# A change to a kernel

A Trainium2 kernel in raw Bass. Each change is traced through the code before it is run; then its result is given, and at the end why.

## The inputs

From the reference program:

~~~python
D_MODEL = 1024
BATCH = 1
SEQ = 256
DEPTH = 2
EPS = 1e-6
PLE_DIM = 256
N_BRANCHES = 4
CONV_CH = 512
CONV_K = 31
SSM_HEADS = 8
SSM_HEAD_DIM = 64
SSM_INNER = SSM_HEADS * SSM_HEAD_DIM
SSM_GROUPS = 2
SSM_STATE = 64
SSM_CONV = 5
SSM_CONV_CH = SSM_INNER + 2 * SSM_GROUPS * SSM_STATE
SSM_CHUNK = 128
ATT_PATTERNS = ((128, 1), (512, 4), (2048, 16))
ATT_GROUPS = len(ATT_PATTERNS)
ATT_HEADS = 8
ATT_HEAD_DIM = 64
ATT_WIDTH = ATT_HEADS * ATT_HEAD_DIM
REL_BUCKETS = 32
REL_MAX_DIST = 1024
FNET_GROUPS = 4
FNET_GROUP_DIM = 128
FNET_WIDTH = FNET_GROUPS * FNET_GROUP_DIM
FFN_DIM = 2816
N_EXPERTS = 8
TOP_K = 2
EXPERT_DIM = 3584
ATT_IN_COLS = 3 * ATT_GROUPS * ATT_WIDTH
CONV_IN_COLS = 2 * CONV_CH
SSM_IN_COLS = SSM_INNER + SSM_CONV_CH + 2 * SSM_HEADS
FNET_IN_COLS = FNET_WIDTH
OFF_CONV = ATT_IN_COLS
OFF_SSM = OFF_CONV + CONV_IN_COLS
OFF_FNET = OFF_SSM + SSM_IN_COLS
IN_COLS = OFF_FNET + FNET_IN_COLS
kernel_name = 'hybrid_parallel_mixer_encoder'
~~~

The reference program's inputs, by name, type and shape:

~~~text
x: float32 [1, 256, 1024]
p: float32 [2, 1, 256, 256]
rel_bias: float32 [32, 24]
norm_mix: float32 [2, 1024]
w_in: float32 [2, 1024, 7440]
conv_dw: float32 [2, 31, 512]
conv_dw_b: float32 [2, 512]
conv_ln_g: float32 [2, 512]
conv_ln_b: float32 [2, 512]
conv_out: float32 [2, 512, 1024]
ssm_conv_w: float32 [2, 5, 768]
ssm_conv_b: float32 [2, 768]
ssm_a_log: float32 [2, 2, 8]
ssm_dt_bias: float32 [2, 2, 8]
ssm_d: float32 [2, 8]
ssm_norm: float32 [2, 512]
ssm_out: float32 [2, 512, 1024]
attn_out: float32 [2, 512, 1024]
fnet_out: float32 [2, 512, 1024]
w_gate: float32 [2, 4, 1024, 1024]
b_gate: float32 [2, 4, 1024]
w_out: float32 [2, 1024, 1024]
norm_ffn: float32 [2, 1024]
ffn_w1: float32 [1, 1024, 2816]
ffn_w3: float32 [1, 1024, 2816]
ffn_w2: float32 [1, 2816, 1024]
moe_router: float32 [1, 1024, 8]
moe_w1: float32 [1, 8, 1024, 3584]
moe_w3: float32 [1, 8, 1024, 3584]
moe_w2: float32 [1, 8, 3584, 1024]
ple_gate: float32 [2, 1024, 1024]
ple_proj: float32 [2, 256, 1024]
final_norm: float32 [1024]
~~~

## The kernel

This version passes the check below. Parts that the changes do not touch are left out, as marked.

~~~python
from contextlib import ExitStack
import math
import numpy as np
import concourse.bass as bass
from concourse import mybir
F32 = mybir.dt.float32
F32R = mybir.dt.float32r
I32 = mybir.dt.int32
U32 = mybir.dt.uint32
ACT = mybir.ActivationFunctionType
ALU = mybir.AluOpType
AX_X = mybir.AxisListType.X
P = 128
D_MODEL = 1024
SEQ = 256
DEPTH = 2
# ... lines 17 to 20 left out
SSM_HEADS, SSM_HEAD_DIM, SSM_GROUPS, SSM_STATE, SSM_CONV = 8, 64, 2, 64, 5
# ... lines 22 to 24 left out
ATT_GROUPS, ATT_HEADS, ATT_HEAD_DIM = 3, 8, 64
ATT_WIDTH = ATT_HEADS * ATT_HEAD_DIM
REL_BUCKETS, REL_MAX_DIST = 32, 1024
# ... lines 28 to 35 left out
KT = D_MODEL // P
TT = SEQ // P
CT = CONV_CH // P
XT = SSM_CONV_CH // P
# ... lines 40 to 45 left out
COLS = BLK // KT
# ... lines 47 to 56 left out
UNIT = BLK // 2
SLOTS = 6
# ... lines 59 to 63 left out
assert DENSE_UNITS % SLOTS == 0 and PASS_UNITS % SLOTS == 0
# ... lines 65 to 72 left out
PK = 0
# ... lines 74 to 76 left out
_CONSTS = (("ident", P), ("upto", P), ("from", P), ("before", P), ("ones", P), ("slots", P),
# ... lines 78 to 98 left out
def trunk_program(nc, x, wm, wd, we, wp, pk_in, cst_in, onehot, relb, out):
    ctx = ExitStack()
    with ctx:
        def sb(name, shape, dt=F32):
            return ctx.enter_context(nc.sbuf_tensor(name, shape, dt))
        def sem(name):
            return ctx.enter_context(nc.semaphore(name))
# ... lines 106 to 109 left out
        mix = sb("mix", [P, KT, SEQ])
        pk = sb("params_sb", [P, PK])
# ... lines 112 to 117 left out
        cnt = sb("cnt", [P, 4])
# ... lines 119 to 143 left out
        ybr = msb("ybr", [P, N_BRANCHES * CT, SEQ])
# ... lines 145 to 164 left out
        whi = sb("whi", [P, SLOTS, UNIT], F32R)
        wlo = sb("wlo", [P, SLOTS, UNIT], F32R)
# ... lines 167 to 184 left out
        onehot_sb = ybr_flat[0:REL_BUCKETS + 1, 0:n_oh].rearrange("p (g c) -> p g c", g=ATT_GROUPS)
# ... lines 186 to 188 left out
        def bank(b, lo=0, n=512):
            return ps[:, 512 * b + lo:512 * b + lo + n]
        def par(name, i=0, n=1):
            return pk[:, AT[name] + i:AT[name] + i + n]
        def con(name, i=0, n=P):
            return cst[:, CAT[name] + i:CAT[name] + i + n]
        s_loaded = [sem(f"ring_loaded{i}") for i in range(RING)]
        s_cst = sem("constants_loaded")
        s_x = sem("x_loaded")
        s_zero = sem("pads_zeroed")
        s_relT = sem("bias_rows_product")
        s_relL = sem("bias_inputs_loaded")
# ... lines 201 to 207 stand in the diff
        s_sd = sem("deviation_ready")
        s_rs = sem("rstd_ready")
        s_xn = sem("xn_ready")
        s_pj = sem("proj_tile_ready")
        s_pf = sem("proj_tile_copied")
        s_glu = sem("glu_ready")
        s_cvw = sem("conv_chain")
        s_xc = sem("ssm_conv_chain")
        s_xa = sem("ssm_conv_active")
        s_dtc = sem("dt_chain")
        s_dta = sem("dt_exp")
        s_lns = sem("ln_sum_ready")
# ... lines 220 to 299 left out
        def load_block(eng, j, src, used=None):
            if used is not None:
                eng.wait_ge(*used)
            eng.dma_start(ring[:, j % RING, :], src).then_inc(s_loaded[j % RING], 16)
        def skip_block(eng, j, used):
            if used is not None:
# ... lines 306 to 309 left out
                return s_pj, l * N_PROJ + (2 * j + 2 + (1 if j >= 9 else 0))
            if j < MIX_BLOCKS - LATE_BLOCKS:
                b, k = divmod(j - PROJ_BLOCKS, BRANCH_BLOCKS)
                return s_br, l * (N_BRANCHES * KT) + (b * KT + (2, 4, 4, 6, 8, 8)[k])
            return s_tl, l * LATE_UNITS + 2 * (j - (MIX_BLOCKS - LATE_BLOCKS) + 1)
        def split_used(block):
            return s_wl, 2 * block + (2 - 2 * RING)
        def ple_used(l, j):
            return s_pl, l * KT + (KT + (KT if j == PLE_BLOCKS - 1 else 2 * j + 2))
        def tile_w(j, half):
            return [ring[:, j % RING, k * COLS + half * P:k * COLS + half * P + P] for k in range(KT)]
        block = ctx.enter_context(nc.Block())
# ... lines 322 to 328 stand in the diff
                for j in range(PLE_BLOCKS, RING):
                    skip_block(sp, j, used(j))
            with sp.Fori(0, DEPTH) as l:
                for j in range(MIX_BLOCKS):
                    if j < PLE_BLOCKS:
                        used = ple_used(l - 1, j)
                    else:
                        used = mixer_used(l, j - RING) if j >= RING else None
                    load_block(sp, j, wm[l, j], used)
                for j in range(MIX_BLOCKS, MIX_ROUNDS * RING):
                    skip_block(sp, j, mixer_used(l, j - RING))
                def first_used(j):
                    at = MIX_ROUNDS * RING - RING + j
                    return mixer_used(l, at) if at < MIX_BLOCKS else None
                with sp.If(l < 1):
                    for j in range(RING):
                        load_block(sp, j, wd[j], first_used(j))
                    with sp.Fori(1, DENSE_CHUNKS // 2) as i:
                        for j in range(RING):
                            load_block(sp, j, wd[i * RING + j], split_used(i * RING + j))
                    for j in range(3):
                        load_block(sp, j, wd[DENSE_CHUNKS // 2 * RING + j], split_used(DENSE_BLOCKS - 3 + j))
                    for j in range(3, RING):
                        skip_block(sp, j, split_used(DENSE_BLOCKS - 3 + j))
                    load_ple(0, lambda j: split_used(DENSE_BLOCKS + 3 + j) if j < 3 else None)
                with sp.Else():
                    for j in range(RING):
                        load_block(sp, j, we[j], first_used(j))
                    def load_round(i, n):
                        for j in range(FIRST_BLOCKS, FIRST_BLOCKS + RING):
                            load_block(sp, j, we[i * RING + j], split_used(i * RING + (n * RING + DENSE_BLOCKS + j)))
                    for j in range(RING, RING + FIRST_BLOCKS):
                        load_block(sp, j, we[j], split_used(DENSE_BLOCKS + j))
                    with sp.Fori(1, N_EXPERTS * PASS_ROUNDS) as i:
                        load_round(i, 0)
                    def finish(n):
                        at = DENSE_BLOCKS + n * PASS_ROUNDS * RING
                        for j in range(FIRST_BLOCKS, RING):
                            skip_block(sp, j, split_used(at + j))
                        load_ple(1, lambda j: split_used(at + RING + j) if j < FIRST_BLOCKS else None)
                    sp.wait_ge(s_rr, 1)
                    n = sp.value_load(passes_sb[0:1, 0:1], min_val=N_EXPERTS, max_val=MAX_PASSES)
                    with sp.If(n > N_EXPERTS):
                        with sp.Fori(0, N_EXPERTS * PASS_ROUNDS) as i:
                            load_round(i, N_EXPERTS * PASS_ROUNDS)
                        finish(MAX_PASSES)
                    with sp.Else():
                        finish(N_EXPERTS)
            sp.wait_ge(s_xn, KT * (2 * DEPTH + 1))
            sp.dma_start(out, xn[:, :, :]).then_inc(s_out, 16)
            sp.wait_ge(s_out, 16)
        @block.tensor
        def _(pe):
            def chain(dst, lhs, rhs):
# ... lines 383 to 395 stand in the diff
                def room(t):
                    if t >= 4:
                        pe.wait_ge(s_pf, base + (t - 3))
                def feature_major(j, t):
                    wait_block(pe, r, j)
                    for half in range(2):
                        room(t + half)
                        m = chain(bank((t + half) % 4, 0, SEQ), tile_w(j, half), [xn[:, k, :] for k in range(KT)])
                        m.then_inc(s_pj, 1)
                def token_major(j, t):
                    wait_block(pe, r, j)
# ... lines 407 to 411 left out
                pe.wait_ge(s_xn, l * (2 * KT) + KT)
# ... lines 413 to 444 left out
            def fnet(l):
                pe.wait_ge(s_pf, l * N_PROJ + T_Q)
                for g in range(FNET_GROUPS):
                    if g >= 2:
                        pe.wait_ge(s_f1c, l * FNET_GROUPS + (g - 1))
                    for tt in range(TT):
                        m = pe.matmul(bank(4 + g % 2, tt * 2 * P, 2 * P), fu[:, g, tt * P:tt * P + P],
                                      con("dft_ch", 0, 2 * P), start=True, stop=True)
# ... lines 453 to 456 left out
            def fnet_tokens(l, g):
# ... lines 458 to 461 left out
                rhs = [con(name, tt * SEQ, SEQ) for name in ("dft_cos", "dft_sin") for tt in range(TT)]
                chain(bank(6 if g % 2 == 0 else 3, 0, SEQ), lhs, rhs).then_inc(s_f2, 1)
            def conv_norm(l, second):
# ... lines 465 to 468 left out
                chain(bank(7, second * SEQ, SEQ), [con("ones")] * CT, [cv[:, t, :] for t in range(CT)]).then_inc(s_lns, 1)
            def ssm_prep(l):
                pe.wait_ge(s_xa, l * XT + XT)
                pe.wait_ge(s_f1c, l * FNET_GROUPS + FNET_GROUPS)
                for tt in range(TT):
                    for c in range(CT):
                        m = pe.transpose(bank(4 + tt, c * P, P), xbc[:, c, tt * P:tt * P + P], con("ident"))
# ... lines 476 to 485 left out
            def ssm_heads(l):
                with pe.Fori(0, 2) as i:
# ... lines 488 to 490 left out
                    for step in range(2):
                        n = l * SSM_HEADS + i * 4 + 2 * step
                        for g in range(SSM_GROUPS):
                            pe.wait_ge(s_ua, n + (g + 1))
                            for part in range(4):
                                m = pe.matmul(bank(g, part * P, P), con("ones"), ua[:, g, part, :], start=True, stop=True)
# ... lines 497 to 507 left out
            def ssm_out(l):
                pe.wait_ge(s_yc, l * SSM_YC + SSM_YC)
                pe.wait_ge(s_pf, l * N_PROJ + N_PROJ)
                for c in range(CT):
                    for tt in range(TT):
                        m = pe.transpose(bank(4 + c // 2, (c % 2) * SEQ + tt * P, P), ys[:, tt, c * P:c * P + P],
                                         con("ident"))
                m.then_inc(s_yt, 1)
            def branch_tile(l, b, m_):
# ... lines 517 to 524 left out
                col = (m_ % 4) * P
                chain(bank(6 + m_ % 2, 0, SEQ),
                      [ring[:, out_j % RING, c * 512 + col:c * 512 + col + P] for c in range(CT)],
                      [ybr[:, b * CT + c, :] for c in range(CT)])
                chain(bank(6 + m_ % 2, SEQ, SEQ), tile_w(j, m_ % 2), [xn[:, k, :] for k in range(KT)]).then_inc(s_br, 1)
            def pair(l, i, half):
# ... lines 531 to 541 left out
                def transposes(u):
# ... lines 543 to 545 left out
                    for b in range(2 * ATT_GROUPS):
                        m = pe.transpose(bank(2 * (u % 2), b * P, P), sa[:, u % 2, b * P:b * P + P], con("ident"))
# ... lines 548 to 571 left out
            def attention(l):
# ... lines 573 to 579 left out
                for c in range(CT):
                    for tt in range(TT):
                        m = pe.transpose(bank(c // 2, (c % 2) * SEQ + tt * P, P), ao[:, tt, c * P:c * P + P],
                                         con("ident"))
                m.then_inc(s_ot, 1)
            def three(dst, lhs, rhs, first, last):
                pe.matmul(dst, lhs[0], rhs[0], start=first, stop=False, skip_group_check=True)
                pe.matmul(dst, lhs[0], rhs[1], start=False, stop=False, skip_group_check=True)
                return pe.matmul(dst, lhs[1], rhs[0], start=False, stop=last, skip_group_check=True)
            def both(hi, lo, *at):
                return hi[at], lo[at]
            def branches(l):
                with pe.Fori(HB, N_BRANCHES) as b:
                    units = l * LATE_UNITS + b * BRANCH_UNITS + (-HB * BRANCH_UNITS)
                    for m_ in range(KT):
# ... lines 595 to 599 left out
                        for u in range(2):
                            pe.wait_ge(s_tl, units + (first + u + 1))
                            for k in range(4 * u, 4 * u + 4):
                                if k % 2 == 0:
                                    pe.wait_ge(s_il, l * KT + (k // 2 + 1))
                                col = (k % 4) * COLS + (m_ % 2) * P
                                three(bank(4 + m_ % 4, SEQ, SEQ),
                                      both(whi, wlo, slice(None), (first + u) % SLOTS, slice(col, col + P)),
                                      both(xhi, xlo, slice(None), k), k == 0, k == KT - 1)
                        pe.wait_ge(s_yl2, l * HB + b + (1 - HB))
                        for c in range(CT):
                            at = m_ // 4 * 6 + 2 + c // 2
                            pe.wait_ge(s_tl, units + (at + 1))
                            col = (c % 2) * 512 + (m_ % 4) * P
                            m = three(bank(4 + m_ % 4, 0, SEQ), both(whi, wlo, slice(None), at % SLOTS, slice(col, col + P)),
                                      both(hhi, hlo, slice(None), c // 2, c % 2), c == 0, c == CT - 1)
                        m.then_inc(s_br, 1)
            def mix_out(l):
# ... lines 618 to 623 stand in the diff
                        for k in range(4 * u, 4 * u + 4):
# ... lines 625 to 633 stand in the diff
                        pe.wait_ge(s_hm, c)
                    for u in range(4):
                        pe.wait_ge(s_wl, units + (u + 1))
                        for k in (2 * u, 2 * u + 1):
                            if slot == 0 and c is None and k % 2 == 0:
                                pe.wait_ge(s_xl, u + 1)
                            for t in range(4):
                                col = (k % 2) * 512 + t * P
                                m = three(bank(t, 0, SEQ), both(whi, wlo, slice(None), (slot + u) % SLOTS,
                                                                slice(col, col + P)),
                                          both(xhi, xlo, slice(None), k), k == 0, k == KT - 1)
                        m.then_inc(s_wu, 1)
                def down(c, slot, units, par_, first=False, last=False):
                    pe.wait_ge(s_hl, c + 1)
                    for half in range(2):
                        pe.wait_ge(s_wl, units + (half + 1))
                        for m_ in range(KT):
                            m = three(bank(4 + m_ // 2, (m_ % 2) * SEQ, SEQ),
                                      both(whi, wlo, slice(None), (slot + half) % SLOTS, slice(m_ * P, m_ * P + P)),
                                      both(hhi, hlo, slice(None), par_, half),
# ... lines 654 to 666 left out
            def route():
                pe.wait_ge(s_xn, 4 * KT)
# ... lines 669 to 672 left out
                for tt in range(TT):
                    for k in range(KT):
                        m = pe.transpose(bank(2 * tt + k // 4, (k % 4) * P, P), xn[:, k, tt * P:tt * P + P], con("ident"))
# ... lines 676 to 678 left out
                chain(bank(5, 0, N_EXPERTS), [con("before")], [msk[:, 0, :]])
                chain(bank(5, N_EXPERTS, N_EXPERTS), [con("ones"), con("before")], [msk[:, 0, :], msk[:, 1, :]])
                chain(bank(5, 2 * N_EXPERTS, N_EXPERTS), [con("ones")] * 2,
                      [msk[:, 0, :], msk[:, 1, :]]).then_inc(s_rp, 1)
                pe.wait_ge(s_xqc, 4)
            def experts(passes):
# ... lines 685 to 687 left out
                def gather(n):
                    pe.wait_ge(s_gw, n + 1)
                    for k in range(KT):
                        m = chain(bank(6 + k // 4, (k % 4) * P, P),
                                  [mix[:, tt * 4 + k // 2, (k % 2) * P:(k % 2) * P + P] for tt in range(TT)],
# ... lines 693 to 695 left out
                def up_unit(cc, u, slot, units):
                    pe.wait_ge(s_wl, units + (u + 1))
                    for k in (2 * u, 2 * u + 1):
                        col = (k % 2) * 512
                        m = three(bank(cc % 2), both(xhi, xlo, slice(None), k, slice(0, P)),
                                  both(whi, wlo, slice(None), (slot + u) % SLOTS, slice(col, col + 512)),
# ... lines 702 to 709 left out
                for q in range(4):
                    pe.matmul(bank(4 + q // 2, (q % 2) * SEQ, SEQ), con("ident"), sca[:, :], start=True, stop=True)
# ... lines 712 to 715 left out
                with pe.Fori(0, n_p) as q:
                    c0 = q * EXP_CHUNKS + DENSE_CHUNKS
                    u0 = q * PASS_UNITS + (DENSE_UNITS + FIRST_UNITS)
                    def step(k, cc, between=None):
                        units = u0 + k * 6
                        pe.wait_ge(s_hm, c0 + k)
                        for u in range(4):
# ... lines 723 to 727 left out
                            if u == 1:
                                pe.wait_ge(s_hm, c0 + k + 1)
                                for half in range(2):
                                    m = pe.transpose(bank(2 + cc % 2, half * P, P), gt[:, 0, half * P:half * P + P],
                                                     con("ident"))
# ... lines 733 to 739 left out
                        for half in range(2):
                            pe.wait_ge(s_wl, units + (5 + half))
                            for col in range(0, D_MODEL, 512):
                                m = three(bank(4 + col // 512), both(hhi, hlo, slice(None), cc % 2, half, slice(0, P)),
                                          both(whi, wlo, slice(None), 2 + half, slice(col, col + 512)),
# ... lines 745 to 755 left out
                    with pe.Fori(2, EXP_CHUNKS // 2 - 1) as i:
                        for c in range(2):
                            step(i * 2 + c, 4 + c)
                    pe.wait_ge(s_ea, q * KT + (KT + 2))
                    for tt in range(TT):
                        m = pe.transpose(bank(6, tt * P, P), gatw[:, tt, :], con("ident"))
                    m.then_inc(s_st, 1)
                    step(EXP_CHUNKS - 2, EXP_CHUNKS - 2)
                    step(EXP_CHUNKS - 1, EXP_CHUNKS - 1)
                done = pe.snap(passes, min_val=N_EXPERTS, max_val=MAX_PASSES)
                pe.wait_ge(s_edc, done + 1)
                pe.wait_ge(s_stc, done + 1)
# ... lines 768 to 774 stand in the diff
                for m_ in range(KT):
                    if m_ % 2 == 0:
                        wait_block(pe, r, m_ // 2)
                    if m_ >= 2:
                        pe.wait_ge(s_pt, l * KT + (m_ - 1))
                    chain(bank(2 * (m_ % 2), 0, SEQ), [ring[:, 4, c * D_MODEL + m_ * P:c * D_MODEL + m_ * P + P]
                                                      for c in range(PLE_DIM // P)],
                          [par("p", c * SEQ, SEQ) for c in range(PLE_DIM // P)])
                    m = chain(bank(2 * (m_ % 2) + 1, 0, SEQ), tile_w(m_ // 2, m_ % 2), [h[:, k, :] for k in range(KT)])
                    m.then_inc(s_pl, 1)
            pe.sem_inc(s_pl, KT)
            pe.sem_inc(s_wu, SLOTS)
            pe.sem_inc(s_r, 2)
            pe.sem_inc(s_s, 1)
            passes = pe.alloc_register("passes_pe")
            pe.wait_ge(s_relL, 32)
            for g in range(ATT_GROUPS):
                m = pe.matmul(ps[0:ATT_HEADS, g * 512:g * 512 + 512],
                              relb_sb[:, g * ATT_HEADS:(g + 1) * ATT_HEADS],
# ... lines 794 to 801 stand in the diff
                ssm_prep(l)
                ssm_heads(l)
                ssm_out(l)
# ... lines 805 to 812 stand in the diff
                with pe.Else():
# ... lines 814 to 827 stand in the diff
                base = l * N_PROJ
                def tile(t, dst, func=ACT.Copy, rows=(0, SEQ)):
                    act.wait_ge(s_pj, base + (t + 1))
                    act.activation(dst, bank(t % 4, *rows), func).then_inc(s_pf, 1)
                for pair in range(2):
                    for c in range(2):
                        tile(4 * pair + c, glu_a[:, pair, c, :])
                    for c in range(2):
                        tile(4 * pair + 2 + c, glu_s[:, pair, c, :], ACT.Sigmoid)
                for c in range(XT):
                    tile(T_XBC + c, xbcp[:, c, SPAD:SPAD + SEQ])
                for j in range(2):
# ... lines 840 to 907 left out
            def gate(l, b, m_, first_bank=6, banks=2):
# ... lines 909 to 911 left out
                act.activation(gs[:, m_ % 2, :], bank(first_bank + m_ % banks, SEQ, SEQ), ACT.Sigmoid,
                               bias=pk[:, bass.ds(b * KT + (AT["b_gate"] + m_), 1)]).then_inc(s_sg, 1)
# ... lines 914 to 946 left out
            def late_high(u, r, j):
                act.wait_ge(s_loaded[j % RING], (r + (j // RING + 1)) * 16)
                lo = u % 2 * UNIT
                act.activation(whi[:, u % SLOTS, :], ring[:, j % RING, lo:lo + UNIT], ACT.Copy).then_inc(s_th, 1)
# ... lines 951 to 957 left out
            def branches(l):
                free_after = (2, 2, 4, 4, 4, 4, 6, 6, 8, 8, 8, 8)
                with act.Fori(HB, N_BRANCHES) as b:
                    done = l * (N_BRANCHES * KT) + b * KT
                    def highs_of(first, n):
                        for u in range(first, first + n):
                            act.wait_ge(s_br, done + (free_after[u - SLOTS] if u >= SLOTS else free_after[u + SLOTS] - KT))
# ... lines 965 to 976 left out
                for k in range(4):
                    act.wait_ge(s_bm, l * (N_BRANCHES * KT) + ((N_BRANCHES - 1) * KT + 2 * k + 4))
                    act.activation(xhi[:, 2 * k:2 * k + 2, :], mix[:, 2 * k:2 * k + 2, :], ACT.Copy).then_inc(s_ih, 1)
                for u in range(2, 8):
                    if u >= SLOTS:
                        act.wait_ge(s_wo, l * KT + 2)
                    late_high(u, l * LAYER0_ROUNDS + N_BRANCHES, PROJ_BLOCKS + u // 2)
            def high(units, first, u, r, j):
                slot = (first + u) % SLOTS
                act.wait_ge(s_loaded[j % RING], (r + (j // RING + 1)) * 16)
                act.wait_ge(s_wu, units + (u + 1))
                lo = (first + u) % 2 * UNIT
                act.activation(whi[:, slot, :], ring[:, j % RING, lo:lo + UNIT], ACT.Copy).then_inc(s_wh, 1)
            def highs(units, first, n, r, j):
                for u in range(n):
# ... lines 992 to 998 stand in the diff
                    act.wait_ge(s_wu, (4 if first else c * 6 + 2) + SLOTS)
                    if not first:
                        act.wait_ge(s_hm, c)
                    act.activation(hs[:, :, :], ps[:, 0:1024].rearrange("p (b t) -> p b t", b=2)[:, :, 0:SEQ],
                                   ACT.Silu).then_inc(s_si, 1)
                    if n:
                        highs(units, 2, 1, r, j)
                    act.wait_ge(s_hm, c + 1)
                    act.activation(hhi[:, par_, :, :], hid[:, :, :], ACT.Copy).then_inc(s_hh, 1)
                    for u in range(1, n):
                        high(units, 2, u, r, j + u // 2)
# ... lines 1010 to 1016 left out
            def route():
                act.wait_ge(s_rc, RC_EXP)
                act.activation(rt[:, :, 1:2], rt[:, :, 0:1], ACT.Exp).then_inc(s_re, 1)
                for j in range(4):
                    act.wait_ge(s_xq, j + 1)
                    tt, half = j // 2, j % 2
                    act.activation(mix[:, tt * 4 + half * 2:tt * 4 + half * 2 + 2, :],
                                   bank(2 * tt + half).rearrange("p (c t) -> p c t", c=2), ACT.Copy).then_inc(s_xqc, 1)
            def experts():
# ... lines 1026 to 1032 left out
                def sums(n):
                    act.wait_ge(s_wu, n * PASS_UNITS + (DENSE_UNITS + FIRST_UNITS + SLOTS))
# ... lines 1035 to 1039 left out
                with act.Fori(0, n_p) as q:
# ... lines 1041 to 1043 left out
                    def chunk(k, cc, j, rr):
                        act.wait_ge(s_wu, u0 + (SLOTS if cc == 0 else k * 6 + (SLOTS - 2)))
# ... lines 1046 to 1060 left out
                    with act.Fori(2, EXP_CHUNKS // 2 - 1) as i:
                        for c in range(2):
                            chunk(i * 2 + c, 4 + c, 4 + 3 * c, r + i)
                    k = EXP_CHUNKS - 2
                    chunk(k, k, 4 + 3 * k, r)
                    tokens(q + 1)
                    chunk(k + 1, k + 1, 7 + 3 * k, r)
                sums(n_p)
            def ple(l):
                for m_ in range(KT):
                    act.wait_ge(s_pl, l * KT + (KT + m_ + 1))
                    if m_ >= 2:
# ... lines 1073 to 1088 stand in the diff
                conv_norm(l)
# ... lines 1090 to 1103 stand in the diff
                dve.wait_ge(s_ms, k + 1)
                dve.tensor_scalar(rms_t[:, 0, :], bank(7, 0, SEQ), 1.0 / D_MODEL, EPS, ALU.mult,
                                  ALU.add).then_inc(s_var, 1)
                dve.wait_ge(s_sd, k + 1)
                dve.reciprocal(rstd[:, :], rms_t[:, 1, :]).then_inc(s_rs, 1)
                dve.wait_ge(s_rs, k + 1)
                for j in range(KT):
                    dve.scalar_tensor_tensor(out=xn[:, j, :], in0=h[:, j, :], scalar=par(gain, j), in1=rstd[:, :],
                                             op0=ALU.mult, op1=ALU.mult).then_inc(s_xn, 1)
            def depthwise(dst, src, taps, w, b, tiles, s, n):
                for tap in range(taps):
                    for c in range(tiles):
                        col = par(w, tap * tiles + c)
                        if tap == 0:
                            i = dve.tensor_scalar(dst[:, c, :], src[:, c, 0:SEQ], col, par(b, c), ALU.mult, ALU.add)
                        else:
                            dve.wait_ge(s, n + ((tap - 1) * tiles + c + 1))
                            i = dve.scalar_tensor_tensor(out=dst[:, c, :], in0=src[:, c, tap:tap + SEQ], scalar=col,
                                                         in1=dst[:, c, :], op0=ALU.mult, op1=ALU.add)
                        i.then_inc(s, 1)
            def ssm_conv(l):
                n = l * (XT * SSM_CONV)
                for c in range(XT):
                    dve.wait_ge(s_pf, l * N_PROJ + (T_XBC + c + 1))
                    for tap in range(SSM_CONV):
                        col = par("ssm_w", tap * XT + c)
                        if tap == 0:
                            i = dve.tensor_scalar(xbc[:, c, :], xbcp[:, c, 0:SEQ], col, par("ssm_b", c), ALU.mult, ALU.add)
                        else:
                            dve.wait_ge(s_xc, n + (c * SSM_CONV + tap))
                            i = dve.scalar_tensor_tensor(out=xbc[:, c, :], in0=xbcp[:, c, tap:tap + SEQ], scalar=col,
                                                         in1=xbc[:, c, :], op0=ALU.mult, op1=ALU.add)
                        i.then_inc(s_xc, 1)
            def time_steps(l):
# ... lines 1138 to 1146 left out
                for tt in range(TT):
                    i = dve.tensor_tensor(raw[:, tt, :], raw[:, tt, :], bias_t, ALU.add)
# ... lines 1149 to 1156 left out
                link(dve.tensor_scalar(dts[:, 4, :], dts[:, 3, :], 2.0, None, ALU.add))
# ... lines 1158 to 1161 left out
                for c in range(15, 1, -2):
                    link(dve.scalar_tensor_tensor(out=dts[:, 1, :], in0=dts[:, 1, :], scalar=1.0 / c,
                                                  in1=dts[:, 7, :], op0=ALU.add, op1=ALU.mult))
                link(dve.scalar_tensor_tensor(out=dts[:, 1, :], in0=dts[:, 1, :], scalar=1.0, in1=dts[:, 6, :],
                                              op0=ALU.add, op1=ALU.mult))
                link(dve.tensor_scalar(dts[:, 2, :], dts[:, 0, :], 0.0, None, ALU.max))
                dt_flat = dt_[:, :, :].rearrange("p t d -> p (t d)")
                link(dve.scalar_tensor_tensor(out=dt_flat, in0=dts[:, 1, :], scalar=2.0, in1=dts[:, 2, :],
                                              op0=ALU.mult, op1=ALU.add))
# ... lines 1171 to 1180 left out
            def conv_norm(l):
                dve.wait_ge(s_lns, l * 2 + 1)
                for c in range(CT):
                    i = dve.scalar_tensor_tensor(out=cvx[:, c, :], in0=bank(7, 0, SEQ), scalar=-1.0 / CONV_CH,
                                                 in1=cv[:, c, :], op0=ALU.mult, op1=ALU.add)
# ... lines 1186 to 1189 left out
                dve.tensor_scalar(rms_t[:, 0, :], bank(7, SEQ, SEQ), 1.0 / CONV_CH, EPS, ALU.mult,
                                  ALU.add).then_inc(s_lnc, 1)
# ... lines 1192 to 1197 left out
            def ssm_scores(l):
                for g in range(SSM_GROUPS):
                    dve.wait_ge(s_bc, l * 2 + (g + 1))
                    src = bank(6 + g)
                    dve.tensor_tensor(sc[:, g, 0, :], src[:, 0:P], con("upto"), ALU.mult)
                    dve.tensor_copy(sc[:, g, 1, :], src[:, P:2 * P])
                    dve.tensor_tensor(sc[:, g, 2, :], src[:, 3 * P:4 * P], con("upto"), ALU.mult)
                    dve.tensor_tensor(sc[:, g, 3, :], src[:, 0:P], con("from"), ALU.mult)
                    dve.tensor_copy(sc[:, g, 4, :], src[:, 2 * P:3 * P])
                    dve.tensor_tensor(sc[:, g, 5, :], src[:, 3 * P:4 * P], con("from"), ALU.mult).then_inc(s_sc, 1)
            def ssm_heads(l):
                with dve.Fori(0, SSM_HEADS // SSM_GROUPS) as hh:
# ... lines 1210 to 1212 left out
                    for g in range(SSM_GROUPS):
                        c0 = (n + g) * SSM_HC
                        dve.wait_ge(s_r, n + (g + 3))
                        for part in range(4):
                            dve.tensor_tensor_reduce(dg[:, part, :], bank(g, part * P, P), con("ident"), -1.0, 0.0, ALU.mult,
                                                     ALU.add, nb[:, g, part:part + 1]).then_inc(s_hc, 1)
                        dve.wait_ge(s_hc, c0 + 4)
                        dve.tensor_tensor(nb[:, g, 4:5], bank(g, P - 1, 1), nb[:, g, 0:1], ALU.add).then_inc(s_hc, 1)
                        dve.tensor_tensor(nb[:, g, 5:6], bank(g, 3 * P, 1), nb[:, g, 3:4], ALU.add).then_inc(s_hc, 1)
                        dve.wait_ge(s_hc, c0 + 6)
                        for b, (row, col) in enumerate(((0, 0), (1, 4), (1, 1), (2, 2), (2, 5), (3, 3))):
                            i = dve.tensor_scalar(ex[:, g, b, :], bank(g, row * P, P), nb[:, g, col:col + 1], 0.0,
                                                  ALU.add, ALU.min)
# ... lines 1226 to 1239 left out
            def head_y(l, hh, n, g):
                dve.wait_ge(s_y, n + (g + 1))
                for tt in range(TT):
                    i = dve.scalar_tensor_tensor(out=ys[:, tt, bass.ds(hh * 64 + g * 256, 64)],
                                                 in0=xs[:, tt, bass.ds(hh * 64 + g * 256, 64)],
                                                 scalar=pk[:, bass.ds(hh + (AT["ssm_d"] + g * 4), 1)],
                                                 in1=bank(2 + g, tt * 64, 64), op0=ALU.mult, op1=ALU.add)
                i.then_inc(s_yh, 1)
            def ssm_out(l):
# ... lines 1249 to 1252 left out
                for tt in range(TT):
                    if tt:
                        dve.wait_ge(s_yc, c0 + 1 + tt)
                    dve.tensor_tensor_reduce(ysq[:, :], ys[:, tt, :], ys[:, tt, :], 1.0, 0.0, ALU.mult, ALU.add,
                                             yst[:, tt:tt + 1]).then_inc(s_yc, 1)
                dve.wait_ge(s_yc, c0 + 3)
                dve.tensor_scalar(yst[:, 2:4], yst[:, 0:2], 1.0 / SSM_INNER, EPS, ALU.mult, ALU.add).then_inc(s_yc, 1)
# ... lines 1260 to 1265 left out
            def gated(l, b, m_, first_bank=6, banks=2):
# ... lines 1267 to 1270 left out
                dve.tensor_tensor(mix[:, m_, :], mix[:, m_, :], gt[:, m_ % 2, :], ALU.add).then_inc(s_bm, 1)
            def pair(l, i, half):
                n = l * UNITS + i * 8 + 4 * half
                def biased(u):
# ... lines 1275 to 1279 left out
                    dve.scalar_tensor_tensor(out=sa[:, u % 2, :], in0=bank(4, 0, GK),
                                             scalar=float(ATT_HEAD_DIM) ** -0.5, in1=bias[u // TT][:, u % TT, :],
                                             op0=ALU.mult, op1=ALU.add).then_inc(s_sb, 1)
# ... lines 1283 to 1313 left out
            def attention(l):
                dve.memset(mix[:, :, :], 0.0).then_inc(s_mz, 1)
# ... lines 1316 to 1319 left out
            def late_low(units, u, j):
                dve.wait_ge(s_th, units + (u + 1))
                lo = u % 2 * UNIT
                dve.tensor_tensor(wlo[:, u % SLOTS, :], ring[:, j % RING, lo:lo + UNIT], whi[:, u % SLOTS, :],
# ... lines 1324 to 1329 left out
            def branches(l):
# ... lines 1331 to 1341 left out
                                      hhi[:, :, :, :].rearrange("p a b t -> p (a b) t"), ALU.subtract).then_inc(s_yl2, 1)
                    lows_of(2, 4)
                    for m_ in range(0, KT, 2):
                        gated(l, b, m_, 4, 4)
                        gated(l, b, m_ + 1, 4, 4)
                        if m_ < 6:
                            lows_of(6 + (0, 2, 6)[m_ // 2], (2, 4, 2)[m_ // 2])
                dve.wait_ge(s_bm, (l + 1) * (N_BRANCHES * KT) + 2)
                input_low(l, 4, mix)
                for u in range(2, 8):
                    late_low(l * LATE_UNITS + HB * BRANCH_UNITS, u, PROJ_BLOCKS + u // 2)
# ... lines 1353 to 1361 stand in the diff
                lo = (first + u) % 2 * UNIT
                dve.tensor_tensor(wlo[:, slot, :], ring[:, j % RING, lo:lo + UNIT], whi[:, slot, :],
                                  ALU.subtract).then_inc(s_wl, 1)
            def lows(units, first, n, j):
                for u in range(n):
                    low(units, first, u, 0, j + (first % 2 + u) // 2)
            def dense():
                for k in range(4):
                    dve.wait_ge(s_xh, k + 1)
                    dve.tensor_tensor(xlo[:, 2 * k:2 * k + 2, :], xn[:, 2 * k:2 * k + 2, :], xhi[:, 2 * k:2 * k + 2, :],
                                      ALU.subtract).then_inc(s_xl, 1)
# ... lines 1373 to 1394 left out
                dve.wait_ge(s_wu, DENSE_UNITS + SLOTS)
                for m_ in range(KT):
                    i = dve.tensor_tensor(h[:, m_, :], h[:, m_, :], bank(4 + m_ // 2, (m_ % 2) * SEQ, SEQ), ALU.add)
                i.then_inc(s_h, 1)
            def route():
# ... lines 1400 to 1413 left out
                for tt in range(TT):
                    for c in range(2):
                        link(dve.tensor_scalar(oh[:, tt, c, :], con("experts", 0, N_EXPERTS), topf[:, tt, c:c + 1], None,
                                               ALU.is_equal))
                    link(dve.tensor_tensor(msk[:, tt, :], oh[:, tt, 0, :], oh[:, tt, 1, :], ALU.add))
                assert done == RC_MASK, done
                dve.wait_ge(s_re, 1)
                link(dve.tensor_scalar(rt[:, :, 2:3], rt[:, :, 1:2], 1.0, None, ALU.add))
                link(dve.reciprocal(rt[:, :, 3:4], rt[:, :, 2:3]))
                link(dve.tensor_tensor(rt[:, :, 4:5], rt[:, :, 3:4], rt[:, :, 1:2], ALU.mult))
                for tt in range(TT):
                    link(dve.tensor_scalar(comb[:, tt, 0:N_EXPERTS], oh[:, tt, 0, :], rt[:, tt, 3:4], None, ALU.mult))
                    link(dve.scalar_tensor_tensor(out=comb[:, tt, 0:N_EXPERTS], in0=oh[:, tt, 1, :], scalar=rt[:, tt, 4:5],
                                                  in1=comb[:, tt, 0:N_EXPERTS], op0=ALU.mult, op1=ALU.add))
# ... lines 1428 to 1434 left out
                link(dve.tensor_scalar(first, bank(5, 0, TT * N_EXPERTS).rearrange("p (t e) -> p t e", t=TT),
                                       1.0, None, ALU.add))
                link(dve.tensor_tensor(first, first, msk[:, :, :], ALU.mult))
                link(dve.tensor_scalar(first, first, -1.0, None, ALU.add))
                link(dve.tensor_scalar(pos[:, :, N_EXPERTS:MAX_PASSES], first, -float(P), None, ALU.add))
                link(dve.tensor_reduce(cnt[:, 0:1], bank(5, 2 * N_EXPERTS, N_EXPERTS), AX_X, ALU.max))
                link(dve.tensor_scalar(cnt[:, 1:2], cnt[:, 0:1], float(P), float(N_EXPERTS), ALU.is_gt, ALU.mult))
                link(dve.tensor_scalar(cnt[:, 1:2], cnt[:, 1:2], float(N_EXPERTS), None, ALU.add))
                dve.tensor_copy(passes_sb[:, :], cnt[:, 1:2]).then_inc(s_rr, 1)
                dve.wait_ge(s_rr, 1)
            def experts():
                n_p = dve.value_load(passes_sb[0:1, 0:1], min_val=N_EXPERTS, max_val=MAX_PASSES)
                def one_hots(n):
                    for tt in range(TT):
                        i = dve.tensor_scalar(gat[:, tt, :], con("slots"), pos[:, tt, bass.ds(n, 1)], None, ALU.is_equal)
# ... lines 1450 to 1459 left out
                def add(n, m_):
# ... lines 1461 to 1463 left out
                    dve.tensor_tensor(h[:, m_, :], h[:, m_, :], bank(6 + m_ % 2, 0, SEQ), ALU.add).then_inc(s_ea, 1)
# ... lines 1465 to 1467 left out
                with dve.Fori(0, n_p) as q:
                    c0 = q * EXP_CHUNKS + DENSE_CHUNKS
                    u0 = q * PASS_UNITS + (DENSE_UNITS + FIRST_UNITS)
                    def chunk(k, cc, j):
# ... lines 1472 to 1474 left out
                        for m_ in {1: (0, 1, 2, 3), 2: (6, 7)}.get(k if k is cc else None, ()):
                            add(q, m_)
# ... lines 1477 to 1482 left out
                        for u in range(2, 6):
                            low(u0 + (k * 6 + 4), 2, u, 0, j + u // 2)
                            if k is cc and k == 1 and u in (3, 4):
                                add(q, u + 1)
                    for k in range(4):
                        chunk(k, k, 4 + 3 * k)
                    with dve.Fori(2, EXP_CHUNKS // 2 - 1) as i:
                        for c in range(2):
                            chunk(i * 2 + c, 4 + c, 4 + 3 * c)
                    k = EXP_CHUNKS - 2
                    chunk(k, k, 4 + 3 * k)
                    tokens(q + 1)
                    chunk(k + 1, k + 1, 7 + 3 * k)
                for m_ in range(KT):
# ... lines 1497 to 1514 stand in the diff
                dve.wait_ge(s_pk, l * 16 + 16)
                norm(l * 2, "norm_mix")
                conv(l)
                ssm_conv(l)
                time_steps(l)
                conv_norm(l)
                ssm_scores(l)
                ssm_heads(l)
                ssm_out(l)
                attention(l)
                branches(l)
                mix_out(l)
                norm(l * 2 + 1, "norm_ffn")
                with dve.If(l < 1):
# ... lines 1529 to 1533 left out
            norm(2 * DEPTH, "final_norm")
        @block.gpsimd
        def _(pool):
            for t in (glu, xbcp):
                pad = PAD if t is glu else SPAD
# ... lines 1539 to 1541 left out
            pool.wait_ge(s_relW, 16)
# ... lines 1543 to 1550 left out
            with pool.Fori(0, DEPTH) as l:
# ... lines 1552 to 1556 left out
                with pool.Fori(0, SSM_HEADS // SSM_GROUPS) as hh:
                    pool.wait_ge(s_dtc, l * DTC + DTC)
                    n = l * SSM_HEADS + hh * 2
                    for g in range(SSM_GROUPS):
                        pool.wait_ge(s_r, n + (g + 1))
                        for d in range(2):
                            for tt in range(TT):
                                col = dta[:, tt, bass.ds(hh + (d * SSM_HEADS + g * 4), 1)]
                                k = pool.tensor_tensor(ua[:, g, 2 * d + tt, :], con("upto" if d == 0 else "from"),
                                                       col.to_broadcast([P, P]), ALU.mult)
# ... lines 1567 to 1570 left out
                with pool.Fori(0, HP) as i:
# ... lines 1572 to 1579 left out
                    with pool.If(i < HP - 1):
# ... lines 1581 to 1617 left out
def _constants():
# ... lines 1619 to 1625 left out
    parts = {"ident": np.eye(P), "upto": t[:, None] <= t[None], "from": t[:, None] >= t[None],
             "before": t[:, None] < t[None], "ones": np.ones((P, P)), "slots": np.tile(t, (P, 1)),
# ... lines 1628 to 1633 left out
        half, hb = window // (2 * dil), REL_BUCKETS // 2
# ... lines 1635 to 1643 left out
def kernel(x, p, rel_bias, norm_mix, w_in, conv_dw, conv_dw_b, conv_ln_g, conv_ln_b, conv_out, ssm_conv_w,
# ... lines 1645 to 1672 left out
    relb = np.concatenate([rel_bias, np.ones((1, rel_bias.shape[1]), rel_bias.dtype)])
    arrays = {
        "x_in": by_token(x[0]),
        "w_mixers": np.stack([_mixer_blocks(w_in[l], w_gate[l], (fnet_out[l], conv_out[l], ssm_out[l], attn_out[l]),
                                            w_out[l]) for l in range(DEPTH)]),
        "w_dense": _dense_blocks(ffn_w1[0], ffn_w3[0], ffn_w2[0]),
        "w_experts": _expert_blocks(moe_w1[0], moe_w3[0], moe_w2[0]),
        "w_ple": np.stack([np.concatenate([_cols(ple_gate[l], 0, D_MODEL), _rows(ple_proj[l])]) for l in range(DEPTH)]),
        "params": np.stack([params(l) for l in range(DEPTH)]),
# ... lines 1682 to 1692 left out
~~~

## The check

Each version is built for the chip and then run in the instruction-level simulator with its race detector on. The run must end, and the outputs must be finite and agree with the reference within bounds. A version can fail by a data race, a semaphore race, a deadlock, NaN or inf, wrong values, a read of memory that it has not written, or a refusal by the build. The simulator fills memory that was never written with NaN and refuses most reads of bytes that still belong to an earlier tile.

## Change 1, to the kernel above

~~~diff
--- before.py
+++ after.py
@@ -201,7 +201,8 @@
         s_relC = sem("bias_rows_copied")
         s_relW = sem("bias_rows_written")
         s_pk = sem("params_loaded")
-        s_h = sem("h_ready")
+        s_h = sem("h_with_ffn")
+        s_hr = sem("h_tile_ready")
         s_sq = sem("squares_ready")
         s_ms = sem("mean_square_ready")
         s_var = sem("variance_ready")
@@ -322,7 +323,9 @@
         @block.sync
         def _(sp):
             sp.dma_start(h[:, :, :], x).then_inc(s_x, 16)
+            sp.dma_start(onehot_sb, onehot).then_inc(s_relL, 16)
             sp.dma_start(cst[:, :], cst_in).then_inc(s_cst, 16)
+            sp.dma_start(pk[:, :], pk_in[0]).then_inc(s_pk, 16)
             def load_ple(l, used):
                 for j in range(PLE_BLOCKS):
                     load_block(sp, j, wp[l, j], used(j))
@@ -383,13 +386,12 @@
                 for k, (a, b) in enumerate(zip(lhs, rhs)):
                     m = pe.matmul(dst, a, b, start=k == 0, stop=k == len(lhs) - 1)
                 return m
-            def norm_sum(k):
-                pe.wait_ge(s_sq, k * 2 + 1)
-                for j in range(KT):
-                    if j == KT // 2:
-                        pe.wait_ge(s_sq, k * 2 + 2)
-                    m = pe.matmul(bank(7, 0, SEQ), con("ones"), mix[:, j, :], start=j == 0, stop=j == KT - 1)
-                m.then_inc(s_ms, 1)
+            def norm_sum(k, j):
+                pe.wait_ge(s_sq, k * KT + (j + 1))
+                m = pe.matmul(bank(7, 0, SEQ), con("ones"), mix[:, j, :], start=j == 0, stop=j == KT - 1,
+                              skip_group_check=True)
+                if j == KT - 1:
+                    m.then_inc(s_ms, 1)
             def project(l):
                 r = l * LAYER0_ROUNDS
                 base = l * N_PROJ
@@ -618,6 +620,8 @@
                 pe.wait_ge(s_bm, (l + 1) * (N_BRANCHES * KT) + 2)
                 units = l * LATE_UNITS + HB * BRANCH_UNITS
                 for m_ in range(KT):
+                    if m_ >= 4:
+                        pe.wait_ge(s_hr, l * (2 * KT) + (m_ - 3))
                     for u in range(2):
                         unit = m_ // 2 * 2 + u
                         pe.wait_ge(s_tl, units + (unit + 1))
@@ -625,9 +629,13 @@
                             if k % 2 == 0:
                                 pe.wait_ge(s_il, l * KT + (4 + k // 2 + 1))
                             col = (k % 4) * COLS + (m_ % 2) * P
-                            m = three(bank(m_, 0, SEQ), both(whi, wlo, slice(None), unit % SLOTS, slice(col, col + P)),
+                            m = three(bank(m_ % 4, 0, SEQ), both(whi, wlo, slice(None), unit % SLOTS, slice(col, col + P)),
                                       both(xhi, xlo, slice(None), k), k == 0, k == KT - 1)
                     m.then_inc(s_wo, 1)
+                    if m_ >= 2:
+                        norm_sum(l * 2 + 1, m_ - 2)
+                norm_sum(l * 2 + 1, KT - 2)
+                norm_sum(l * 2 + 1, KT - 1)
             def dense():
                 def up(c, slot, units):
                     if c is not None:
@@ -768,7 +776,7 @@
                 for m_ in range(KT):
                     scatter(done, m_)
             def ple(l, passes):
-                pe.wait_ge(s_h, l * 3 + 3)
+                pe.wait_ge(s_h, l + 1)
                 r = l * (LAYER0_ROUNDS - DENSE_ROUNDS) + pe.snap(passes, min_val=0, max_val=MAX_PASSES) * PASS_ROUNDS \
                     + l + (MIX_ROUNDS + DENSE_ROUNDS)
                 wait_block(pe, r, 4)
@@ -794,8 +802,9 @@
                               onehot_sb[:, g, :], start=True, stop=True)
             m.then_inc(s_relT, 1)
             pe.wait_ge(s_cst, 16)
+            for j in range(KT):
+                norm_sum(0, j)
             with pe.Fori(0, DEPTH) as l:
-                norm_sum(l * 2)
                 pe.wait_ge(s_pk, l * 16 + 16)
                 project(l)
                 fnet(l)
@@ -805,8 +814,6 @@
                 attention(l)
                 branches(l)
                 mix_out(l)
-                pe.wait_ge(s_h, l * 3 + 2)
-                norm_sum(l * 2 + 1)
                 pe.reg_mov(passes, 0)
                 with pe.If(l < 1):
                     dense()
@@ -814,14 +821,16 @@
                     route()
                     experts(passes)
                 ple(l, passes)
-            norm_sum(2 * DEPTH)
+                for j in range(KT):
+                    norm_sum(l * 2 + 2, j)
         @block.scalar
         def _(act):
-            def norm_squares(k, ready):
-                act.wait_ge(s_h, ready)
-                for half in range(2):
-                    sl = slice(half * KT // 2, (half + 1) * KT // 2)
-                    act.activation(mix[:, sl, :], h[:, sl, :], ACT.Square).then_inc(s_sq, 1)
+            def squares(ready):
+                for j in range(KT):
+                    if ready is not None:
+                        act.wait_ge(s_hr, ready + (j + 1))
+                    act.activation(mix[:, j, :], h[:, j, :], ACT.Square).then_inc(s_sq, 1)
+            def norm_root(k):
                 act.wait_ge(s_var, k + 1)
                 act.activation(rms_t[:, 1, :], rms_t[:, 0, :], ACT.Sqrt).then_inc(s_sd, 1)
             def project(l):
@@ -992,7 +1001,7 @@
                     high(units, first, u, r, j + (first % 2 + u) // 2)
             def dense():
                 for k in range(4):
-                    act.wait_ge(s_xn, 2 * KT)
+                    act.wait_ge(s_xn, KT + 2 * k + 2)
                     act.activation(xhi[:, 2 * k:2 * k + 2, :], xn[:, 2 * k:2 * k + 2, :], ACT.Copy).then_inc(s_xh, 1)
                 highs(0, 0, 8, MIX_ROUNDS, 0)
                 def chunk(c, par_, n, units, r, j, first=False):
@@ -1073,16 +1082,16 @@
                         act.wait_ge(s_pt, l * KT + (m_ - 1))
                     act.activation(gs[:, m_ % 2, :], bank(2 * (m_ % 2) + 1, 0, SEQ), ACT.Sigmoid).then_inc(s_pg, 1)
             act.dma_start(relb_sb, relb).then_inc(s_relL, 16)
-            act.dma_start(onehot_sb, onehot).then_inc(s_relL, 16)
+            act.wait_ge(s_x, 16)
+            squares(None)
             act.wait_ge(s_relT, 1)
             act.activation(rows_sb, ps[0:ATT_HEADS, 0:3 * 512].rearrange("p (g c) -> p g c", g=3),
                            ACT.Copy).then_inc(s_relC, 1)
             act.wait_ge(s_relC, 1)
             act.dma_start(scratch.ap(), rows_sb).then_inc(s_relW, 16)
             with act.Fori(0, DEPTH) as l:
-                act.wait_ge(s_h, l * 3 + 1)
-                act.dma_start(pk[:, :], pk_in[l]).then_inc(s_pk, 16)
-                norm_squares(l * 2, l * 3 + 1)
+                norm_root(l * 2)
+                act.wait_ge(s_relW, 16)
                 act.wait_ge(s_pk, l * 16 + 16)
                 project(l)
                 fnet(l)
@@ -1090,14 +1099,18 @@
                 ssm_heads(l)
                 attention(l)
                 branches(l)
-                norm_squares(l * 2 + 1, l * 3 + 2)
+                squares(l * (2 * KT))
+                norm_root(l * 2 + 1)
                 with act.If(l < 1):
                     dense()
                 with act.Else():
                     route()
                     experts()
                 ple(l)
-            norm_squares(2 * DEPTH, 3 * DEPTH + 1)
+                squares(l * (2 * KT) + KT)
+                with act.If(l < DEPTH - 1):
+                    act.dma_start(pk[:, :], pk_in[DEPTH - 1]).then_inc(s_pk, 16)
+            norm_root(2 * DEPTH)
         @block.vector
         def _(dve):
             def norm(k, gain):
@@ -1353,9 +1366,7 @@
             def mix_out(l):
                 for m_ in range(KT):
                     dve.wait_ge(s_wo, l * KT + (m_ + 1))
-                    i = dve.tensor_tensor(h[:, m_, :], h[:, m_, :], bank(m_, 0, SEQ), ALU.add)
-                i.then_inc(s_h, 1)
-                dve.wait_ge(s_h, l * 3 + 2)
+                    dve.tensor_tensor(h[:, m_, :], h[:, m_, :], bank(m_ % 4, 0, SEQ), ALU.add).then_inc(s_hr, 1)
             def low(units, first, u, r, j):
                 slot = (first + u) % SLOTS
                 dve.wait_ge(s_wh, units + (u + 1))
@@ -1497,18 +1508,16 @@
                     add(n_p, m_)
                 dve.memset(cnt[:, 3:4], 0.0).then_inc(s_h, 1)
             def ple(l):
-                dve.wait_ge(s_h, l * 3 + 3)
+                dve.wait_ge(s_h, l + 1)
                 for m_ in range(KT):
                     dve.wait_ge(s_pg, l * KT + (m_ + 1))
                     dve.tensor_tensor(mix[:, m_, :], gs[:, m_ % 2, :], bank(2 * (m_ % 2), 0, SEQ),
                                       ALU.mult).then_inc(s_pt, 1)
                 dve.wait_ge(s_pt, l * KT + KT)
-                dve.tensor_tensor(h[:, :, :], h[:, :, :], mix[:, :, :], ALU.add).then_inc(s_h, 1)
-                dve.wait_ge(s_h, l * 3 + 4)
+                for m_ in range(KT):
+                    dve.tensor_tensor(h[:, m_, :], h[:, m_, :], mix[:, m_, :], ALU.add).then_inc(s_hr, 1)
             dve.sem_inc(s_bm, 2)
             dve.sem_inc(s_ea, 2)
-            dve.wait_ge(s_x, 16)
-            dve.memset(cnt[:, 2:3], 0.0).then_inc(s_h, 1)
             dve.wait_ge(s_zero, 2)
             dve.wait_ge(s_cst, 16)
             with dve.Fori(0, DEPTH) as l:
~~~

### Trace

1. Hunks in order.
- `s_h` is renamed and `s_hr` is new.
- SP now issues onehot (`s_relL`) and `pk_in[0]` (`s_pk`).
- `norm_sum(k, j)` is one matmul into bank 7, with a wait per tile on `s_sq`.
- PE `mix_out` uses banks `m_ % 4`, waits on `s_hr` from tile 4, and weaves in `norm_sum`.
- PE `ple` waits on `s_h` at l + 1.
- PE runs norm 0 before the loop and norm l*2+2 at the end of the body.
- ACT is split into `squares` (mix, `s_sq`) and `norm_root`.
- `dense` waits `KT + 2*k + 2` on `s_xn`.
- The ACT prologue runs `squares(None)` before `s_relT`. ACT's loop body gains a wait on `s_relW`, and the layer 1 pk load moves under an If.
- DVE `mix_out` and `ple` signal `s_hr` per tile. The wait on `s_x` and, in `mix_out` and at the end of `ple`, those on `s_h` by DVE itself are gone, as is the memset of `cnt[:, 2:3]`.

2. Counts of `s_h`. Dense ends with `i.then_inc(s_h, 1)`, giving 1. Layer 1 experts end with `dve.memset(cnt[:, 3:4], 0.0).then_inc(s_h, 1)`, giving 2. PE's and DVE's `ple` wait for l + 1, so 1 and then 2. These match, and the name stays defined for both uses.

3. Counts of `s_hr`. Layer 0: mix_out takes it 0→8 and ple 8→16. Layer 1: 24, then 32. ACT `squares(l * (2 * KT))` waits 1..8 and then 17..24; `squares(l * (2 * KT) + KT)` waits 9..16 and then 25..32. Each wait names exactly the add of tile j.

4. Counts of `s_sq`. The prologue gives 8, layer 0 gives 16 and 24, and layer 1 gives 32 and 40. `norm_sum(k, j)` waits k*8+j+1: k=0 has 1..8, k=1 has 9..16, k=2 (end of layer 0) has 17..24, k=3 has 25..32 and k=4 has 33..40. `s_ms` rises once per k to 5, and DVE waits k+1 for k=0..4. `norm_root` is called with 0, 1, 2, 3, 4, the same sequence as `s_var`. All agree.

5. Does the bank reuse in mix_out overwrite a tile not yet added? At m_=4 PE waits `s_hr` base+1, which is the add of tile 0, also in bank 0. At m_=7 it waits base+4, tile 3 in bank 3. Tiles 0..3 start on banks last used by attention, long before the wait on `s_bm`. No write can meet the DVE read of the same bank.

6. Bank 7 in mix_out. The late branches use bank 4 + m_%4, so gate and gated read bank 7. The first `norm_sum(l*2+1, 0)` needs `s_sq` 9, thus `s_hr` 1, thus DVE past its last gated. Could a `start=True` elsewhere clear the open group's bits? The Trainium skill's PSUM page says first_mm clears only its own bank and the quadrants written. The interleaved groups lie in banks 0..3, and bank 7's other half is not written until the sum ends. The open sum is intact.

7. Possible deadlock in mix_out. After m_=2 PE waits for square 0. ACT must first finish `late_high` for u=6,7, which waits `s_wo` at l*KT+2; that is signalled by m_=1, before the PE wait. DVE must finish `late_low` up to u=7 (needs `s_th` from those highs) before adding tile 0, whose `s_wo` is already 1. Then `s_hr` 1, `s_sq` 9, and PE proceeds. For m_=7, norm_sum 5 needs add 5, after m_=5. The two tail sums need adds 6 and 7, whose tiles PE has already produced. The ring loads of those late blocks wait on `s_tl`, not on `s_wo`. No cycle.

8. Contents of mix. Square j overwrites mix[j]. Its last readers are ACT's xhi copies, whose `s_ih` DVE waits on in `input_low(l, 4, mix)`, and that `input_low` itself, issued before the adds and followed by `s_il`, which PE waits on before the first `s_wo`. In ple, DVE add j reads mix[j] and then signals `s_hr`; ACT writes afterwards. The later attention memset or route copies of mix follow `s_ms`, hence PE's reads. These orderings hold.

9. DVE lost its wait on `s_x` and those on `s_h` in `mix_out` and at the end of `ple`. Is norm's read of h ordered after the writes? `s_ms` comes after all eight `s_sq`, each after `s_hr` j+1, or after `act.wait_ge(s_x, 16)` for norm 0. The VectorE page warns that same-engine read after write needs a semaphore; this round trip through ACT and PE supplies it. The adds in ple wait `s_pt` for mix and `s_h` for h.

10. Prologue. `s_relL` gets 16 from SP and 16 from ACT; PE waits 32, so only both complete DMAs satisfy it. PE order is bias matmuls into banks 0..2, `s_relT`, `s_cst`, norm 0. ACT's squares depend only on `s_x`, so no cycle arises. Can project overwrite banks 0..2 while ACT reads them for rows? project waits `s_xn` 8, DVE needs `s_sd`, and `norm_root(0)` comes after ACT waited `s_relC`. That wait closes it.

11. rows_sb and relb_sb are in left-out lines. Squares now write mix before `s_relT`. In the old code squares also followed the rows DMA with no wait on `s_relW`, so rows_sb in mix would have been unordered there. relb_sb's place is not shown, though onehot_sb sits in ybr_flat. The added `act.wait_ge(s_relW, 16)` holds ACT's project until the rows have left, and thus DVE's work after `s_pf`.

12. pk. The initial load brings `s_pk` to 16; at l=0 ACT issues `pk_in[1]`, giving 32; at l=1 nothing is issued. Waits are l*16+16. Readers in layer 0: PE `par("p")` precedes `s_pl`, ACT `s_pg`, DVE `s_pt` and `s_hr`. ACT's gate bias precedes `s_sg`. DVE norm gains precede `s_xn`, which ACT awaited in dense up to KT+8=16. ACT issues the DMA after `s_hr` 16, the same point as the old `s_h` 4. Final norm reads `pk_in[1]`, as before.

13. Dense xhi. k=0 waits `s_xn` 10 for tiles 0,1; k=3 waits 16. Overwriting xhi is safe because `s_ms` for norm 1 follows every mix_out matmul. `up` writes banks 0..3 after `s_xl`, later than the DVE adds; `down` reaches bank 7 after `s_hl`, later than norm's read.

14. End-of-layer norm_sum in bank 7. Dense's bank 7 was read by DVE before `s_h`, and the experts' by `add` before the memset. PE ple waited on `s_h`. The `cnt[:, 2:3]` memset served only as a signal in the printed lines; route uses columns 0 and 1.

15. Weighing. Counts, banks and cycles close on the printed lines. The riskiest new access is the woven norm_sum into bank 7 reading mix; it is closed by `pe.wait_ge(s_sq, k * KT + (j + 1))` together with `act.wait_ge(s_hr, ready + (j + 1))`. The residual risk is relb_sb's unseen place. The forecast is a pass.

Verdict before the run: it passes the check (chance of passing: 84 in 100).

### Result

The version passed the check.

## Why change 1 passed

A near version failed with a data race:

~~~text
RaceCondition: Single-core race (core 0)
WRITE(ybr) without proper synchronization with prior op READ(ybr) that updates bias_rows_written to 16, but this WRITE only waited on bias_rows_written >= 0. The prior op is SDMA packets on HWDGE queue of Activation (qActDynamicHW) engines 0,1,2,3,4,5,6,7 (#1 on engine 0).
Prior Instruction I-4721 : ACT DMACopy wait:S[bias_rows_copied]>=1 out=[dt.float32@bias_rows_set:[[1536, 8], [1, 1536]]] in=[dt.float32@ybr_set+2048:[[4096, 8], [1, 1536]]] queue=qActDynamicHW mode=Copy oob_is_err=True cce_op=AluOpType.bypass single_packet=False ant_dge_precooked=True  update:S[bias_rows_written]+=16
[cut]
~~~

From that version to this one:

~~~diff
--- before.py
+++ after.py
@@ -1092,4 +1092,5 @@
             with act.Fori(0, DEPTH) as l:
                 norm_root(l * 2)
+                act.wait_ge(s_relW, 16)
                 act.wait_ge(s_pk, l * 16 + 16)
                 project(l)
~~~

The weakest spot is the bias-rows read in the prologue. ACT issues `act.dma_start(scratch.ap(), rows_sb).then_inc(s_relW, 16)`. The near version's message shows that DMA reading `ybr`, with a later WRITE(ybr) that waited only on `bias_rows_written >= 0`. The two versions differ by one line, `act.wait_ge(s_relW, 16)`, placed before ACT's `project(l)`. The message does not name the writer; it is likely a write in ACT's `project(l)`.

The kernel before the change had no such wait. There, `act.dma_start(pk[:, :], pk_in[l]).then_inc(s_pk, 16)` followed the rows DMA on ACT's own queue, and the engines waited on `s_pk`. The checker likely took that as order. The change moves the first pk load to SP, so `s_pk` says nothing about the rows. By the Trainium skill's DMA page, completion is not FIFO per issuing engine, and only the full semaphore count shows that a DMA is done. The new wait is therefore a sound order.

Elsewhere the `s_sq`, `s_hr`, `s_h` and `s_pk` counts match their waits, and `pe.wait_ge(s_hr, l * (2 * KT) + (m_ - 3))` protects each reused bank.

On a chip. No chip run of this version is shown, and a pass in the simulator leaves that open.

The trace in hindsight. The forecast was right. Step 11 decided it: it named the added `act.wait_ge(s_relW, 16)` as what holds later work until the rows have left. It did not place `rows_sb` in `ybr`, nor see that moving the pk load off ACT's queue likely made the wait necessary. Recounted: `s_sq` reaches 40, `s_hr` 32, `s_h` 2, `s_pk` 32, all as stated. Step 11 leaned on left-out lines for `rows_sb` and `relb_sb`. The near message places the rows in `ybr`, and the pass settles the `relb_sb` doubt for the simulator only.

To carry over. When a DMA moves to another issuing engine, check which earlier DMA on the old queue relied on its semaphore. Give that earlier transfer its own full-count wait before its source buffer is reused.
